# A change to a kernel

A Trainium2 kernel in Tile. Each change is traced through the code before it is run; then its result is given, and at the end why.

## The inputs

From the reference program:

~~~python
D_MODEL = 1024
BATCH = 1
SEQ = 512
DEPTH = 1
DEC_BATCH = 8
DEC_SEQ = 4
PAST_LEN = 1024
PAGE_SIZE = 128
EPS = 1e-6
GLA_HEADS = 4
GLA_DK = D_MODEL // 2 // GLA_HEADS
GLA_DV = D_MODEL // GLA_HEADS
GLA_RANK = 16
GLA_TAU = 16.0
GLA_CHUNK = 64
GLA_SCALE = GLA_DK ** -0.5
DSW_GROUPS = ((128, 1), (512, 4), (2048, 16))
DSW_N_GROUPS = len(DSW_GROUPS)
DSW_HEADS = 4
DSW_HEAD_DIM = 64
DSW_SCALE = DSW_HEAD_DIM ** -0.5
BAND_BLOCK = 128
ROPE_THETA = 10000.0
D_FF = -(-8 * D_MODEL // (3 * 256)) * 256
GLA_QK_W = GLA_HEADS * GLA_DK
GLA_V_W = GLA_HEADS * GLA_DV
DSW_W = DSW_N_GROUPS * DSW_HEADS * DSW_HEAD_DIM
DSW_OUT_W = DSW_HEADS * DSW_HEAD_DIM
IN_SIZES = (GLA_QK_W, GLA_QK_W, GLA_V_W, GLA_V_W, GLA_RANK, DSW_W, DSW_W, DSW_W, D_MODEL, D_MODEL)
IN_W = sum(IN_SIZES)
IN_OFFSETS = tuple(int(o) for o in np.cumsum(IN_SIZES)[:-1])
kernel_name = "gla_dilated_window_hybrid_adaln_step"
_drawn_inputs = setup_inputs
def setup_inputs(seed: int = 0) -> dict:
    key = jax.random.key(seed)
    ks = jax.random.split(key, 24)
    nrm = lambda k, shape, scale: jax.random.normal(k, shape, jnp.float32) * scale
    D = D_MODEL
    kv_shape = lambda win: (DEPTH, DEC_BATCH, min(win, PAST_LEN), 2, DSW_HEADS, DSW_HEAD_DIM)
    return {
        "x_prompt": nrm(ks[0], (BATCH, SEQ, D), 1.0),
        "x_sample": nrm(ks[1], (DEC_BATCH, DEC_SEQ, D), 1.0),
        "state_gla": nrm(ks[2], (DEPTH, DEC_BATCH, GLA_HEADS, GLA_DK, GLA_DV), 1.0),
        "cache_kv_w128": nrm(ks[3], kv_shape(DSW_GROUPS[0][0]), 1.0),
        "cache_kv_w512": nrm(ks[4], kv_shape(DSW_GROUPS[1][0]), 1.0),
        "cache_kv_w2048": nrm(ks[5], kv_shape(DSW_GROUPS[2][0]), 1.0),
        "c_prompt": nrm(ks[6], (BATCH, D), 1.0),
        "c_sample": nrm(ks[7], (DEC_BATCH, D), 1.0),
        "norm1_g": 1.0 + nrm(ks[8], (DEPTH, D), 0.05),
        "norm2_g": 1.0 + nrm(ks[9], (DEPTH, D), 0.05),
        "w_ada": nrm(ks[10], (DEPTH, D, 6 * D), 0.5 * D ** -0.5),
        "b_ada": nrm(ks[11], (DEPTH, 6 * D), 0.02),
        "w_in": nrm(ks[12], (DEPTH, D, IN_W), D ** -0.5),
        "b_in": nrm(ks[13], (DEPTH, IN_W), 0.02),
        "w_alpha2": nrm(ks[14], (DEPTH, GLA_RANK, GLA_QK_W), GLA_RANK ** -0.5),
        "b_alpha2": nrm(ks[15], (DEPTH, GLA_QK_W), 0.1),
        "gla_norm_g": 1.0 + nrm(ks[16], (DEPTH, GLA_DV), 0.05),
        "w_proj_a": nrm(ks[17], (DEPTH, GLA_V_W, D), GLA_V_W ** -0.5),
        "w_proj_b": nrm(ks[18], (DEPTH, DSW_OUT_W, D), DSW_OUT_W ** -0.5),
        "w_out": nrm(ks[19], (DEPTH, D, D), D ** -0.5),
        "w_up": nrm(ks[20], (DEPTH, D, 2 * D_FF), D ** -0.5),
        "w_down": nrm(ks[21], (DEPTH, D_FF, D), D_FF ** -0.5),
        "normf_g": 1.0 + nrm(ks[22], (D,), 0.05),
    }
def setup_inputs(seed=0):
    import zlib
    import numpy as np
    out = dict(_drawn_inputs(seed))
    spreads = {}
    factors = {'norm2_g': 4.054, 'gla_norm_g': 8.0}
    for name, (base, spread) in spreads.items():
        noise = np.random.default_rng([zlib.crc32(name.encode()), seed]).standard_normal(out[name].shape)
        drawn = base * np.exp(spread * noise) if base else spread * noise
        out[name] = __import__('jax').numpy.asarray(drawn.astype(out[name].dtype))
    for name, factor in factors.items():
        out[name] = (out[name] * factor).astype(out[name].dtype)
    return out
~~~

## The kernel

This version passes the check below. Parts that the changes do not touch are left out, as marked.

~~~python
from contextlib import ExitStack
import numpy as np
import concourse.bass as bass
from concourse import mybir
F32 = mybir.dt.float32
F32R = mybir.dt.float32r
AF = mybir.ActivationFunctionType
ALU = mybir.AluOpType
AX = mybir.AxisListType
PSUM = bass.MemoryType.PSUM
D = 1024
NP = 512
NB = 8
NS = 4
T = NP + NB * NS
NH = T // 2
KD = D // 128
DFF = 2816
KF = DFF // 128
PAST = 1024
EPS = 1e-6
OFF = dict(gq=0, gk=512, gv=1024, gr=2048, glr=3072, dq=3088, dk=3856, dv=4624, ga=5392, gb=6416)
NEG = -1.0e30
FT = {}
# ... lines 25 to 27 left out
NFT = len(FT)
CA = {}
# ... lines 30 to 35 left out
NA = _o
CB = ["cos", "sin", "wal4", "glrw", "bvs", "glam", "m12", "pm0", "pm1", "bvg0", "bvg1", "bvd0", "bvd1"]
NRAW = 2112
GB_ORDER = [("gb", m) for m in range(6)] + [("pb", 0), ("pb", 1), ("gb", 6), ("pb", 2), ("pb", 3), ("gb", 7)]
GB_ORDER += [("pb", m) for m in range(4, 8)]
def up_order():
    seq = []
    for m in range(KF):
        seq += [("u1", m), ("u2", m)]
    return seq
def _tables():
    f = np.float32
    half = 32
    inv = (10000.0 ** (-(np.arange(half, dtype=f) / f(half)).astype(np.float64))).astype(f)
    pos = np.concatenate([np.arange(NP, dtype=f), np.tile(PAST + np.arange(NS, dtype=f), NB)])
    ang = (pos[:, None] * inv[None, :]).astype(f).astype(np.float64)
    c, s = np.cos(ang).astype(f).T, np.sin(ang).astype(f).T
    cos = np.concatenate([c, c, c, c], 0)
    sin = np.concatenate([-s, s, -s, s], 0)
    return cos, sin
def prep(inp):
    f = np.float32
    inp = {k: np.asarray(v) for k, v in inp.items()}
    W = inp["w_in"][0]
    A = {}
    x = np.concatenate([inp["x_prompt"][0], inp["x_sample"].reshape(NB * NS, D)], 0)
    A["xT"] = np.ascontiguousarray(x.T.reshape(KD, 128, T))
    def slab(w):
        k, n = w.shape
        return w.reshape(k // 128, 128, n).transpose(1, 0, 2).reshape(128, -1)
    def ft(n, i):
        return W[:, OFF[n] + 128 * i: OFF[n] + 128 * (i + 1)]
# ... lines 68 to 101 left out
    def adap(c0, c1):
        pcs.append(slab(np.concatenate([wa[:, c0:c0 + 128], wa[:, c1:c1 + 128]], 1)))
# ... lines 104 to 113 left out
    def put(n, v):
        a, b = CA[n]
        ca[:v.shape[0], a:b] = v.reshape(v.shape[0], -1)
# ... lines 117 to 151 left out
    put("gms", np.tile(gms, (4, 1)))
# ... lines 153 to 170 left out
    def putb(n, v, c0=0):
        i = CB.index(n)
        cb[i, :v.shape[0], c0:c0 + v.shape[1]] = v
# ... lines 174 to 208 left out
    def kT(cache):
        k = cache[0][:, :, 0]
        r = k.shape[1]
        return k.reshape(NB, r, 2, 2, 64).transpose(3, 4, 0, 2, 1).reshape(128, NB, 2, r)
    def vv(cache):
        return cache[0][:, :, 1].reshape(NB, -1, 256)
# ... lines 215 to 228 left out
    A["rest"] = np.ascontiguousarray(c2[0].reshape(NB, 64, 16, 512)[:, :, 4:])
    return A
OUTS = {
    "y": (KD, 128, T), "sp": (4, 128, 256),
    "kp0": (2, 128, 128), "kp1": (2, 128, 512), "kp2": (2, 128, 512),
    "vp0": (128, 256), "vp1": (128, 4, 256), "vp2": (128, 4, 256),
    "ss": (4, 128, 2048),
    "kn0": (128, NB * 2, 128), "kn1": (4, 128, 16, 128), "kn2": (2, 128, 2080),
    "vn0": (4, 124, 512), "vn1": (4, 127, 2048), "vn2": (4, 64, 2048), "vnew": (96, 256),
    "rest": (NB, 64, 12, 512),
}
def finish(o):
    y = o["y"].reshape(D, T).T
    yp = np.ascontiguousarray(y[:NP]).reshape(1, NP, D)
    ys = np.ascontiguousarray(y[NP:]).reshape(NB, NS, D)
    sp = o["sp"].reshape(1, 1, 4, 128, 256)
    def kp(a):
        n = a.shape[2]
        return a.reshape(4, 64, n).transpose(2, 0, 1)
    def vp(a):
        return a.reshape(NP, 4, 64)
    kvp = [np.stack([kp(o["kp%d" % g]), vp(o["vp%d" % g]) if g else o["vp0"].reshape(128, 4, 64)], 1)[None, None]
           for g in range(3)]
    ss = o["ss"].transpose(1, 0, 2).reshape(128, NB, 4, 256).transpose(1, 2, 0, 3)[None]
    vnew = o["vnew"].reshape(3, NB, NS, 4, 64)
    def kb(a):
        r = a.shape[-1]
        return a.reshape(2, 64, NB, 2, r).transpose(2, 4, 3, 0, 1).reshape(NB, r, 4, 64)
    kn0 = kb(o["kn0"].reshape(128, NB, 2, 128))
    vn0 = o["vn0"].reshape(4, 124, 2, 256).transpose(0, 2, 1, 3).reshape(NB, 124, 4, 64)
    kv0 = np.stack([kn0, np.concatenate([vn0, vnew[0]], 1)], 2)[None]
    k1 = o["kn1"].transpose(1, 0, 2, 3).reshape(128, NB, 2, 4, 128).transpose(0, 1, 2, 4, 3).reshape(128, NB, 2, 512)
    v1 = o["vn1"].reshape(4, 127, 2, 4, 256).transpose(0, 2, 1, 3, 4).reshape(NB, 508, 4, 64)
    kv1 = np.stack([kb(k1), np.concatenate([v1, vnew[1]], 1)], 2)[None]
    k2 = o["kn2"].transpose(1, 0, 2).reshape(128, NB, 2, 4, 65)
    k2 = kb(np.ascontiguousarray(k2.transpose(0, 1, 2, 4, 3)).reshape(128, NB, 2, 260)).reshape(NB, 65, 4, 4, 64)
    v2 = o["vn2"].reshape(4, 64, 2, 4, 256).transpose(0, 2, 1, 3, 4).reshape(NB, 64, 4, 4, 64)
    rest = o["rest"].reshape(NB, 64, 12, 2, 4, 64)
    used = np.stack([k2[:, :64], v2], 3)
    old = np.concatenate([used, rest], 2).reshape(NB, 1024, 2, 4, 64)
    new = np.stack([k2[:, 64], vnew[2]], 2)
    kv2 = np.concatenate([old, new], 1)[None]
    return (yp, ys, sp, kvp[0], kvp[1], kvp[2], ss, kv0, kv1, kv2)
class Body:
    def __init__(self, tc, I, O):
        self.tc, self.nc, self.I, self.O = tc, tc.nc, I, O
        self.lanes = [[], [], []]
        self.late = []
        self.nid = 0
    def t2(self, name="t", dt=F32, pool=None):
        self.nid += 1
        return (pool or self.heap).tile([128, T], dt, tag="t2", name="%s_%d" % (name, self.nid))
    def kv(self, name="kv"):
        self.nid += 1
        return self.kvp.tile([128, NRAW], F32, tag="kv", name="%s_%d" % (name, self.nid))
    def mm(self):
        self.nid += 1
        return self.pmm.tile([128, 2, 512], F32, tag="mm", name="mm_%d" % self.nid)
    def sd(self):
        self.nid += 1
        return self.psd.tile([128, 512], F32, tag="sd", name="sd_%d" % self.nid)
    def c(self, n):
        a, b = CA[n]
        return self.ca[:, a:b]
    def bias(self, n, i):
        j = CA["bft"][0] + FT[(n, i)]
        return self.ca[:, j:j + 1]
    def nbias(self, n, i):
        j = FT[(n, i)]
        return self.nb[:, j:j + 1]
    def cbt(self, n, w=T):
        t = self.t2(n)
        self.nc.sync.dma_start(t[:, :w], self.I["cb"][CB.index(n)][:, :w])
        return t
    def tick(self, n=1):
        for _ in range(n):
            self.pump()
    def pump(self, lanes=None):
        for l in lanes or range(len(self.lanes)):
            q = self.lanes[l]
            while q:
                try:
                    next(q[0])
                    break
                except StopIteration:
                    q.pop(0)
        late, self.late = self.late, []
        for n, fn in late:
            if n <= 0:
                fn()
            else:
                self.late.append((n - 1, fn))
    def drain(self, l):
        while self.lanes[l]:
            self.pump((l,))
    def later(self, fn, n=1):
        self.late.append((n, fn))
    def store(self, dst, src, n=1):
        self.later(lambda: self.nc.sync.dma_start(dst, src), n)
    def act_set(self, i):
        nc = self.nc
        nc.scalar.add_instruction(mybir.InstLoadActFuncSet(name=nc.get_next_instruction_name(), act_func_set_id=i,
                                                           ins=[], outs=[]))
    def w_init(self):
        self.raw = {}
        self.chunks = {}
        self.npiece = 0
        self.nchunk = 0
        self.pos = 0
        self.total = self.I["wst"].shape[0]
    def w_dma(self, upto):
        while self.npiece < min(upto, self.total):
            self.nid += 1
            t = self.rawp.tile([128, 2048], F32, tag="raw", name="raw_%d" % self.npiece)
            self.nc.sync.dma_start(t, self.I["wst"][self.npiece])
            self.raw[self.npiece] = t
            self.npiece += 1
    def w_split(self, upto):
        while self.nchunk <= min(upto, 2 * self.total - 1):
            c = self.nchunk
            p = c // 2
            self.w_dma(p + 1)
            src = self.raw[p][:, (c % 2) * 1024:(c % 2 + 1) * 1024]
            hi = self.hip.tile([128, 1024], F32R, tag="hi", name="hi_%d" % c)
            lo = self.hip.tile([128, 1024], F32R, tag="lo", name="lo_%d" % c)
            self.nc.scalar.copy(hi, src)
            self.nc.vector.tensor_sub(lo, src, hi)
            self.chunks[c] = (hi, lo)
            self.chunks.pop(c - 4, None)
            self.nchunk += 1
            if c % 2 == 1:
                self.raw.pop(p - 3, None)
                self.w_dma(p + 3)
    def w_heap(self, n):
        assert self.pos % 8 == 0
        assert self.nchunk * 8 <= self.pos + 8
        out = []
        b = self.pos
        self.pos += n
        while b < self.pos:
            w = min(4, self.pos - b)
            c, o = divmod(b, 8)
            if c in self.chunks:
# ... lines 372 to 380 left out
            if b % 16 == 0:
                self.w_dma(b // 16 + 2)
        self.nchunk = max(self.nchunk, -(-self.pos // 8))
        return out
    def w_get(self, n):
        b = self.pos
        self.pos += n
        c, o = divmod(b, 8)
        assert (b + n - 1) // 8 == c
        self.w_split(c + 1)
        hi, lo = self.chunks[c]
        return hi[:, o * 128:(o + n) * 128], lo[:, o * 128:(o + n) * 128]
    @staticmethod
    def halves(ps):
        return [ps[:, 0, :NH], ps[:, 1, :NH]]
    def mm_k(self, outs, w, x, first, last):
        wh, wl = w
        xh, xl = x
        nc = self.nc
        for h in range(2):
            nc.tensor.matmul(outs[h], lhsT=wh, rhs=xh[:, h * NH:(h + 1) * NH], start=first, stop=False)
        for h in range(2):
            nc.tensor.matmul(outs[h], lhsT=wh, rhs=xl[:, h * NH:(h + 1) * NH], start=False, stop=False)
        for h in range(2):
            nc.tensor.matmul(outs[h], lhsT=wl, rhs=xh[:, h * NH:(h + 1) * NH], start=False, stop=last)
    def fm_tile(self, X, ws=None):
        ps = self.mm()
        outs = self.halves(ps)
        n = len(X)
        for k in range(n):
            self.mm_k(outs, ws[k] if ws else self.w_get(1), X[k], k == 0, k == n - 1)
        return ps
    @staticmethod
    def two(t):
        return t[:, :].rearrange("p (h n) -> p h n", h=2)
    def split(self, src, name, pool=None):
        hi = self.t2(name + "h", F32R, pool)
        lo = self.t2(name + "l", F32R, pool)
        self.nc.scalar.copy(hi, src)
        self.nc.vector.tensor_sub(lo, src, hi)
        return hi, lo
    def ada_load(self, p):
        t = self.kv("ada")
        self.nc.sync.dma_start(t[:, :2048], self.I["wada"][p])
        return t
    def ada_mm(self, w, psum):
        nc = self.nc
        pa = psum()
        c = self.csil
        for k in range(KD):
            j = k % 4
            nc.tensor.matmul(pa[32 * j:32 * j + 32, :256], lhsT=c[:, 32 * k:32 * k + 32],
                             rhs=w[:, 256 * k:256 * k + 256], start=(k < 4), stop=(k >= 4))
        sb = self.sm.tile([128, 256], F32, tag="adasb", name="adasb_%d" % self.bump(), bufs=2)
        nc.scalar.copy(sb, pa[:, :256])
        return sb, pa
    def ada_sum(self, t):
        sb, pa = t
        nc = self.nc
        sel = self.c("sel")
        nc.tensor.matmul(pa[:, 256:265], lhsT=sb[:, 0:128], rhs=sel, start=True, stop=True)
        nc.tensor.matmul(pa[:, 272:281], lhsT=sb[:, 128:256], rhs=sel, start=True, stop=True)
        return pa[:, 256:288]
    def ada_shift_scale(self, po, A, B, ng, ish, isc, t):
        nc = self.nc
        ba, b1 = self.c("bada"), self.b1
        nc.vector.tensor_scalar(B[:, t, :], po[:, 0:9], ba[:, 8 * ish + t:8 * ish + t + 1], None, op0=ALU.add)
        nc.vector.tensor_scalar(A[:, t, :], po[:, 16:25], b1[:, 8 * isc + t:8 * isc + t + 1], ng[:, t:t + 1],
                                op0=ALU.add, op1=ALU.mult)
    def ada_gate(self, po, G, ig, t):
        nc = self.nc
        ba = self.c("bada")
        for e in range(2):
            i = 8 * ig + t + e
            nc.vector.tensor_scalar(G[:, t + e, :], po[:, 16 * e:16 * e + 9], ba[:, i:i + 1], None, op0=ALU.add)
# ... lines 456 to 475 left out
    def bc(self, v):
        return v.unsqueeze(2).to_broadcast([128, 8, 4])
    def modulate(self, dst, src, A, B, t, c0=0, c1=T):
        nc = self.nc
        e = min(c1, NP)
        nc.scalar.activation(dst[:, c0:e], src[:, c0:e], AF.Identity, bias=B[:, t, 0:1], scale=A[:, t, 0:1])
        if c1 == T:
            s3 = src[:, NP:T].rearrange("p (b s) -> p b s", s=4)
            d3 = dst[:, NP:T].rearrange("p (b s) -> p b s", s=4)
            nc.vector.tensor_mul(d3, s3, self.bc(A[:, t, 1:9]))
            nc.vector.tensor_add(d3, d3, self.bc(B[:, t, 1:9]))
    def rstd(self, psh, scale, eps):
        nc = self.nc
        r = self.t2("rstd")
        for h in range(2):
            nc.scalar.activation(r[:, h * NH:(h + 1) * NH], psh[h], AF.Ln, bias=eps, scale=scale)
        nc.scalar.activation(r, r, AF.Exp, scale=-0.5)
        return r
    def run(self):
        nc, tc, I, O = self.nc, self.tc, self.I, self.O
        with ExitStack() as es:
            P = lambda **k: es.enter_context(tc.tile_pool(**k))
# ... lines 498 to 503 left out
            with ExitStack() as em:
                Q = lambda **k: em.enter_context(tc.tile_pool(**k))
# ... lines 506 to 514 left out
    def startup(self):
        nc, I = self.nc, self.I
        self.w_init()
        self.ca = self.cp.tile([128, NA], F32, name="ca")
# ... lines 519 to 523 left out
        def load(k):
            if k % 5 < 2:
                ada[k] = self.kv("ada")
            else:
                ada[k] = self.rawp.tile([128, 2048], F32, tag="raw", name="ada_%d" % self.bump())
            nc.sync.dma_start(ada[k][:, :2048], I["wada"][k])
            ws[k] = self.t2("ws")
            nc.sync.dma_start(ws[k][:, :384], I["ws"][k])
        for k in range(5):
            load(k)
        self.ones = self.cp.tile([128, 128], F32, name="ones")
        nc.vector.memset(self.ones, 1.0)
        self.eps = self.cp.tile([128, 2], F32, name="eps")
        nc.vector.memset(self.eps[:, 0:1], EPS)
        nc.vector.memset(self.eps[:, 1:2], EPS * 128.0)
        self.b1 = self.cp.tile([128, 48], F32, name="b1")
        nc.vector.tensor_scalar_add(self.b1, self.c("bada"), 1.0)
        self.csil = self.cp.tile([128, 256], F32, name="csil")
# ... lines 542 to 547 left out
        mk = lambda n: self.cp.tile([128, 8, 9], F32, name=n)
        self.A2, self.B2, self.G1, self.G2 = mk("A2"), mk("B2"), mk("G1"), mk("G2")
        A, B = mk("A1"), mk("B1")
        self.hs = self.cp.tile([128, KD, 32], F32, name="hs")
        self.dec = self.cp.tile([128, 4, 8], F32, name="dec")
        self.fac = self.cp.tile([128, 4, 3, 8], F32, name="fac")
        nc.gpsimd.memset(self.fac, 1.0)
        self.h = []
        with self.tc.tile_pool(name="pstart", bufs=1, space=PSUM) as pp:
            acc = lambda: pp.tile([128, 2, 512], F32, tag="acc", bufs=3, name="acc_%d" % self.bump())
            s1 = lambda: pp.tile([128, 512], F32, tag="s1", bufs=2, name="s1_%d" % self.bump())
# ... lines 559 to 561 left out
            def warm(n):
                for _ in range(n):
                    nc.tensor.matmul(pw[:, 0, :128], lhsT=self.ones, rhs=self.ones, start=True, stop=True)
            warm(34)
            sq = [self.t2("sq") for _ in range(KD)]
# ... lines 567 to 572 left out
            for h in range(2):
                nc.tensor.matmul(ps[:, h, :NH], lhsT=self.ones, rhs=ss[:, h * NH:(h + 1) * NH], start=True, stop=True)
            r = self.rstd(self.halves(ps), 1.0 / D, self.eps[:, 0:1])
            wsp = {}
            def early(k):
                (nc.gpsimd if k % 3 == 2 else nc.vector).tensor_mul(x[k], x[k], r)
                wk = ws.pop(k)
                wh, wl = self.t2("wsh", F32R), self.t2("wsl", F32R)
                nc.scalar.copy(wh[:, :384], wk[:, :384])
                nc.gpsimd.tensor_sub(wl[:, :384], wk[:, :384], wh[:, :384])
                wsp[k] = (wh, wl)
            def prep(k, t):
                self.ada_shift_scale(self.ada_sum(t), A, B, self.c("n1g"), 0, 1, k)
                self.modulate(x[k], x[k], A, B, k)
                self.h.append(self.split(x[k], "h"))
                nc.gpsimd.tensor_copy(self.hs[:, k, :], x[k][:, NP:T])
# ... lines 589 to 596 left out
            for k in range(KD):
# ... lines 598 to 608 left out
                for m in range(3):
                    self.mm_k(self.halves(accs[m]), (wh[:, 128 * m:128 * m + 128], wl[:, 128 * m:128 * m + 128]),
                              self.h[k], k == 0, k == KD - 1)
                    if m == 1:
                        t = self.ada_mm(ada.pop(k + 2), s1) if k + 2 < KD else None
            self.w_split(0)
            p2 = [s1(), s1()]
            w = self.gw[0]
# ... lines 617 to 622 left out
            for m in range(3):
                self.kd[m] = self.evac_bias(accs[m], "gk", m)
            self.w_split(1)
            self.lr = self.t2("lr")
            for h in range(2):
                nc.scalar.activation(self.lr[:, h * NH:(h + 1) * NH], p2[h][:, :NH], AF.Identity, bias=self.c("glrb"))
    def bump(self):
        self.nid += 1
        return self.nid
    def evac_bias(self, ps, n, i):
        t = self.t2(n)
        self.nc.scalar.activation(self.two(t), ps[:, :, :NH], AF.Identity, bias=self.bias(n, i))
        return t
    def gates(self):
# ... lines 637 to 645 left out
        for hd in range(4):
            b2 = self.c("ba2")[:, hd:hd + 1]
            ab, mn = self.t2("ab"), self.t2("mn")
            for h in range(2):
                z = self.sd()
                nc.tensor.matmul(z[:, :NH], lhsT=wal[:, 128 * hd:128 * hd + 128], rhs=lr[:, h * NH:(h + 1) * NH],
                                 start=True, stop=True)
                sl = slice(h * NH, (h + 1) * NH)
                nc.scalar.activation(ab[:, sl], z[:, :NH], AF.Abs, bias=b2)
# ... lines 655 to 684 left out
    def gla_head(self, hd):
# ... lines 686 to 695 left out
        for j in range(4):
            s = 128 * j
            nc.tensor.matmul(pa[:, s:s + 64], lhsT=kd[:, s:s + 128], rhs=qg[:, s:s + 64], start=True, stop=True)
            nc.tensor.matmul(pa[:, s + 64:s + 128], lhsT=km[:, s:s + 128], rhs=qg[:, s + 64:s + 128], start=True, stop=True)
        att = self.t2("att")
        nc.vector.tensor_mul(att[:, :NP].rearrange("p (j c) -> p j c", j=4), pa[:, :].rearrange("p (j c) -> p j c", j=4),
                             self.glam[:, 0:128].unsqueeze(1).to_broadcast([128, 4, 128]))
        pq = self.sd()
        nc.tensor.matmul(pq[r, :128], lhsT=kl[:, NP:T], rhs=ident, start=True, stop=True)
        nc.tensor.matmul(pq[r, 128:160], lhsT=kd[:, NP:T], rhs=qg[:, NP:T], start=True, stop=True)
        nc.scalar.copy(self.kls[r, :], pq[r, :128])
        nc.vector.tensor_mul(self.ats[r, :], pq[r, 128:160], self.c("gms")[r, :])
# ... lines 708 to 712 left out
        S = {}
# ... lines 714 to 716 left out
        for j in range(4):
            nc.tensor.matmul(us[j // 2][:, o(j)], lhsT=klt[:, 128 * j:128 * j + 128], rhs=v(j), start=True, stop=True)
        for j in range(4):
            u, t = us[j // 2][:, o(j)], st[j // 2][:, o(j)]
# ... lines 721 to 728 left out
        for half in range(2):
            ps = self.sd()
            hs = slice(128 * half, 128 * half + 128)
            for j in range(4):
                c = slice(128 * j, 128 * j + 128)
                nc.tensor.matmul(ps[:, c], lhsT=v(j)[:, hs], rhs=att[:, c], start=True, stop=(j == 0))
                if j:
                    nc.tensor.matmul(ps[:, c], lhsT=S[j][:, hs], rhs=qp[:, c], start=False, stop=True)
            self.o[2 * hd + half] = self.t2("o")
            nc.scalar.copy(self.o[2 * hd + half][:, :NP], ps)
        self.qg[hd] = None
        yield
    def s0_load(self, i):
        t = self.kv("s0")
        self.nc.sync.dma_start(t[:, :2048], self.I["s0"][i])
        return t
    def gla_sample(self):
# ... lines 746 to 750 left out
        for i in range(4):
            cur = nxt
            nxt = self.s0_load(i + 1) if i < 3 else None
            for bb in range(2):
                b = 2 * i + bb
                for hd in range(4):
                    nc.tensor.matmul(acc[32 * hd:32 * hd + 32, :256], lhsT=self.qgbd[:, hd, b, :],
                                     rhs=cur[:, (bb * 4 + hd) * 256:(bb * 4 + hd + 1) * 256], start=(b == 0), stop=False)
            yield
        for hd in range(4):
            r = slice(32 * hd, 32 * hd + 32)
            nc.tensor.matmul(acc[r, :256], lhsT=self.ats[r, :], rhs=self.vs[r, :], start=False, stop=True)
        ot = self.sm.tile([128, 256], F32, tag="osT", name="osT", bufs=1)
        nc.scalar.copy(ot, acc[:, :256])
# ... lines 765 to 775 left out
    def gla_state(self):
        nc = self.nc
        def load(n):
            hd, half = divmod(n, 2)
            ts = []
            for i in (2 * half, 2 * half + 1):
                t = self.t2("s0")
                src = self.I["s0"][i].rearrange("p (b h v) -> p b h v", b=2, h=4)[:, :, hd, :]
                nc.sync.dma_start(t[:, :512].rearrange("p (b v) -> p b v", b=2), src)
                ts.append(t)
            return ts
# ... lines 787 to 795 left out
        nc.vector.tensor_sub(vl, self.vs, vh)
        yield
        for hd in range(4):
            r = slice(32 * hd, 32 * hd + 32)
            for q, (a, b) in enumerate(((kh, vh), (kh, vl), (kl, vh))):
                d = slice(32 * q, 32 * q + 32)
                nc.scalar.copy(ks[d, 128 * hd:128 * hd + 128], a[r, :])
                nc.scalar.copy(vs[hd // 2][d, 256 * (hd % 2):256 * (hd % 2) + 256], b[r, :])
            if hd == 1:
                yield
        mb = self.c("mb")
        def masked(n):
            hd, half = divmod(n, 2)
            km = self.t2("klm", F32R)
            nc.gpsimd.tensor_mul(km[0:96, :512].rearrange("p (b k) -> p b k", b=4),
                                 ks[0:96, 128 * hd:128 * hd + 128].unsqueeze(1).to_broadcast([96, 4, 128]),
                                 mb[0:96, 4 * half:4 * half + 4].unsqueeze(2).to_broadcast([96, 4, 128]))
            return km
        km = masked(0)
        yield
        for n in range(8):
            hd, half = divmod(n, 2)
            cur, kc = nxt, km
            if n < 7:
                nxt, km = load(n + 1), masked(n + 1)
            for i in range(2):
                u = self.sd()
                for bb in range(2):
                    nc.tensor.matmul(u[:, 256 * bb:256 * bb + 256], lhsT=kc[0:96, 256 * i + 128 * bb:256 * i + 128 * bb + 128],
                                     rhs=vs[hd // 2][0:96, 256 * (hd % 2):256 * (hd % 2) + 256], start=True, stop=True)
                for bb in range(2):
                    b = 4 * half + 2 * i + bb
                    s = cur[i][:, 256 * bb:256 * bb + 256]
                    nc.vector.scalar_tensor_tensor(out=s, in0=s, scalar=self.dec[:, hd, b:b + 1],
                                                   in1=u[:, 256 * bb:256 * bb + 256], op0=ALU.mult, op1=ALU.add)
                dst = self.O["ss"][2 * half + i].rearrange("p (b h v) -> p b h v", b=2, h=4)[:, :, hd, :]
                self.store(dst, cur[i][:, :512].rearrange("p (b v) -> p b v", b=2), 0)
            yield
    def v_sample_k(self, pa, k, b, n):
        j = k % 4
        raw = self.raw[b // 16][:, (b % 16) * 128:(b % 16) * 128 + n]
        self.nc.tensor.matmul(pa[32 * j:32 * j + 32, :n], lhsT=self.hs[:, k, :], rhs=raw, start=(k < 4), stop=(k >= 4))
    def gv_slice(self, n):
        nc = self.nc
        bv = self.cbt("bvg%d" % n, 512)
        pa = self.sd()
        ps = [self.mm(), self.mm()]
        for k in range(KD):
            wh, wl = self.w_get(4)
            self.v_sample_k(pa, k, self.pos - 4, 512)
            if k in (1, 3, 5):
                self.pump()
            for tt in range(4):
                out = ps[tt // 2][:, tt % 2, :]
                xh, xl = (t[:, 128 * tt:128 * tt + 128] for t in self.h[k])
                nc.tensor.matmul(out, lhsT=xh, rhs=wh, start=(k == 0), stop=False)
                nc.tensor.matmul(out, lhsT=xh, rhs=wl, start=False, stop=False)
                nc.tensor.matmul(out, lhsT=xl, rhs=wh, start=False, stop=(k == KD - 1))
        for tt in range(4):
            t = self.t2("v")
            nc.vector.tensor_add(t[:, :512], ps[tt // 2][:, tt % 2, :], bv[:, :512])
            self.v[n].append(t)
        sb = self.t2("vsp")
        nc.scalar.copy(sb[:, :512], pa)
        self.pump()
        q = self.sd()
        for e in range(2):
            hd = 2 * n + e
            r = slice(32 * hd, 32 * hd + 32)
            nc.tensor.matmul(q[r, :256], lhsT=self.c("sel32"), rhs=sb[:, 256 * e:256 * e + 256], start=True, stop=True)
        r = slice(64 * n, 64 * n + 64)
        nc.vector.tensor_add(self.vs[r, :], q[r, :256], self.bvs[r, 0:256])
    def dv_group(self, g):
        nc = self.nc
        pa = self.sd()
        ps = [self.mm(), self.mm()]
        for k in range(KD):
            wh, wl = self.w_get(2)
            self.v_sample_k(pa, k, self.pos - 2, 256)
            if k == 3:
                self.pump()
            for tt in range(4):
                out = ps[tt // 2][:, tt % 2, :256]
                sl = slice(128 * tt, 128 * tt + 128) if g == 0 else slice(tt, NP, 4)
                xh, xl = (t[:, sl] for t in self.h[k])
                nc.tensor.matmul(out, lhsT=xh, rhs=wh, start=(k == 0), stop=False)
                nc.tensor.matmul(out, lhsT=xh, rhs=wl, start=False, stop=False)
                nc.tensor.matmul(out, lhsT=xl, rhs=wh, start=False, stop=(k == KD - 1))
        bv = self.bvd[g // 2][:, 256 * (g % 2):256 * (g % 2) + 256]
        va = []
        for i in range(2):
            t = self.t2("va")
            nc.vector.tensor_add(t[:, :512].rearrange("p (t v) -> p t v", t=2), ps[i][:, :, :256],
                                 bv.unsqueeze(1).to_broadcast([128, 2, 256]))
            va += [t[:, 0:256], t[:, 256:512]]
            if g > 0:
                self.store(self.O["vp%d" % g][:, 2 * i:2 * i + 2, :], t[:, :512].rearrange("p (t v) -> p t v", t=2))
        if g == 0:
            self.store(self.O["vp0"], va[3])
        self.va.append(va)
        sb = self.t2("vsp")
        nc.scalar.copy(sb[:, :256], pa[:, :256])
        self.pump()
        self.pump((0,))
        q = self.sd()
        r = slice(32 * g, 32 * g + 32)
        nc.tensor.matmul(q[r, :256], lhsT=self.c("sel32"), rhs=sb[:, :256], start=True, stop=True)
        nc.vector.tensor_add(self.vsd[r, :], q[r, :256], self.bvs[r, 256:512])
    def rope(self, ps, n, g, pair):
        nc = self.nc
        b = self.bias(n, 2 * g + pair)
        qs = self.t2("qs")
        for q in range(4):
            s = q ^ 1
            nc.scalar.activation(self.two(qs)[32 * q:32 * q + 32], ps[32 * s:32 * s + 32, :, :NH], AF.Identity,
                                 bias=b[32 * s:32 * s + 32])
        out = self.t2("rope")
        nc.vector.scalar_tensor_tensor(out=self.two(out), in0=ps[:, :, :NH], scalar=b, in1=self.two(self.cos),
                                       op0=ALU.add, op1=ALU.mult)
        nc.gpsimd.tensor_mul(qs, qs, self.sin)
        nc.vector.tensor_add(out, out, qs)
        i = 2 * g + pair
        dst = self.qsm if n == "dq" else self.ksm
        nc.gpsimd.tensor_copy(dst[:, i, :], out[:, NP:T])
        if n == "dk":
            if g == 0:
                self.store(self.O["kp0"][pair], out[:, 384:512])
            else:
                self.store(self.O["kp%d" % g][pair], out[:, :512])
        return out
    def attn_pair(self, pair):
        nc = self.nc
        ident = self.c("ident")
        P = {}
        mx = self.sm.tile([128, 2, 12], F32, tag="mx", name="mx%d" % pair, bufs=1)
        own = self.glam[:, 128:256]
        both = self.glam[:, 256:512]
        for e in range(2):
            r = slice(64 * e, 64 * e + 64)
            q0, k0 = self.q[0][pair], self.k[0][pair]
            A, B = self.sd(), self.sd()
            nc.tensor.matmul(A[:, 0:128], lhsT=q0[r, 0:128], rhs=k0[r, 0:128], start=True, stop=True)
            nc.tensor.matmul(A[:, 128:384], lhsT=q0[r, 128:256], rhs=k0[r, 0:256], start=True, stop=True)
            for i in range(2):
                nc.tensor.matmul(B[:, 256 * i:256 * i + 256], lhsT=q0[r, 128 * (i + 2):128 * (i + 3)],
                                 rhs=k0[r, 128 * (i + 1):128 * (i + 3)], start=True, stop=True)
            pa, pb = self.t2("pA"), self.t2("pB")
            nc.vector.tensor_add(pa[:, :384], A[:, :384], self.glam[:, 128:512])
# ... lines 944 to 950 left out
            for g in (1, 2):
                qq, kk = self.q[g][pair], self.k[g][pair]
                C = self.sd()
                for i in range(4):
                    nc.tensor.matmul(C[:, 128 * i:128 * i + 128], lhsT=qq[r, i:NP:4], rhs=kk[r, i:NP:4],
                                     start=True, stop=True)
                pc = self.t2("pC")
                m = self.m12[:, 128 * (g - 1):128 * g]
# ... lines 959 to 971 left out
        M = self.t2("M")
# ... lines 973 to 979 left out
        for i in range(4):
            nc.tensor.matmul(ps[:, 2 * i:2 * i + 2], lhsT=M[0:2, 128 * i:128 * i + 128], rhs=self.c("negi")[0:2, :],
                             start=True, stop=True)
            nc.tensor.matmul(ps[:, 8 + 2 * i:10 + 2 * i], lhsT=M[0:2, i:NP:4], rhs=self.c("negi")[0:2, :],
                             start=True, stop=True)
        nm = self.sm.tile([128, 16], F32, tag="nm", name="nm%d" % pair, bufs=1)
        nc.vector.tensor_copy(nm, ps[:, :16])
        PT = {}
        for e in range(2):
            def ex(t, c0, c1, col):
                nc.scalar.activation(t[:, c0:c1], t[:, c0:c1], AF.Exp, scale=0.125, bias=nm[:, col + e:col + e + 1])
# ... lines 991 to 1037 left out
    def attn_sample(self):
        nc, I, O = self.nc, self.I, self.O
        ident = self.c("ident")
        qbd = [self.cm.tile([128, 32, 32], F32, tag="bd", name="qbd%d" % p, bufs=2) for p in range(2)]
        for p in range(2):
            nc.gpsimd.memset(qbd[p], 0.0)
        def set_q(g):
            for p in range(2):
                for e in range(2):
                    r = slice(64 * e, 64 * e + 64)
                    nc.gpsimd.tensor_copy(qbd[p][r, :, 2 * p + e], self.qsm[r, 2 * g + p, :])
        def new_k(dst, g, b0, nb):
            for p in range(2):
                nc.gpsimd.tensor_copy(dst(p), self.ksm[:, 2 * g + p, 4 * b0:4 * (b0 + nb)].rearrange("p (b s) -> p b s", s=4))
# ... lines 1052 to 1118 left out
        M = self.sm.tile([128, 3, 8], F32, tag="sM", name="sM", bufs=1)
# ... lines 1120 to 1126 left out
        den = self.sm.tile([128, 3, 8], F32, tag="sden", name="sden", bufs=1)
# ... lines 1128 to 1136 left out
        dmr = self.sm.tile([128, 8, 4], F32, tag="dmr", name="dmr", bufs=1)
        nc.vector.tensor_mul(dmr, self.c("dm").unsqueeze(1).to_broadcast([128, 8, 4]),
                             den[:, 0, :].unsqueeze(2).to_broadcast([128, 8, 4]))
        pnc = self.sm.tile([128, 96], F32, tag="pnc", name="pnc", bufs=1)
# ... lines 1141 to 1171 left out
        def load_v(i):
            a, b_, c_ = self.t2("vg0"), self.kv("vg1"), self.kv("vg2")
            nc.sync.dma_start(a[:, :512], I["vg0"][i])
            nc.sync.dma_start(b_[:, :2048], I["vg1"][i])
            nc.sync.dma_start(c_[0:64, :2048], I["vg2"][i])
            return a, b_, c_
# ... lines 1178 to 1180 left out
        for i in range(4):
            v0, v1, v2 = cur
            acc = self.sd()
            for bb in range(2):
                b = 2 * i + bb
                o = slice(256 * bb, 256 * bb + 256)
                cb = slice(128 * (b % 4), 128 * (b % 4) + 128)
                nc.tensor.matmul(acc[:, o], lhsT=pT[0, b // 4][:, cb], rhs=v0[:, o], start=True, stop=False)
                nc.tensor.matmul(acc[:, o], lhsT=pn[b // 4][0:96, cb], rhs=self.vsd[0:96, :], start=False, stop=False)
                for g, vv, kk in ((1, v1, 128), (2, v2, 64)):
                    for s in range(4):
                        lhsT = pT[g, b // 4][0:kk, 128 * (b % 4) + 32 * s:128 * (b % 4) + 32 * s + 32]
                        nc.tensor.matmul(acc[32 * s:32 * s + 32, o], lhsT=lhsT,
                                         rhs=vv[0:kk, (4 * bb + s) * 256:(4 * bb + s + 1) * 256],
                                         start=False, stop=(g == 2))
            nc.sync.dma_start(O["vn0"][i], v0[4:128, :512])
            nc.sync.dma_start(O["vn1"][i], v1[1:128, :2048])
# ... lines 1198 to 1206 left out
            for bb in range(2):
                for p in range(2):
                    nc.tensor.matmul(ps[:, 8 * p + 4 * bb:8 * p + 4 * bb + 4],
                                     lhsT=am[:, 256 * bb + 128 * p:256 * bb + 128 * p + 128], rhs=self.c("rsel"),
                                     start=True, stop=True)
            for p in range(2):
                nc.vector.tensor_copy(self.ob[p][:, NP + 8 * i:NP + 8 * i + 8], ps[:, 8 * p:8 * p + 8])
            yield
    def ob_split(self):
        self.obs = [self.split(self.ob[p], "ob") for p in range(2)]
        self.ob = None
    def gla_norm(self, hd):
# ... lines 1219 to 1225 left out
        for h in range(2):
            nc.tensor.matmul(ps[h][:, :NH], lhsT=self.ones, rhs=s0[:, h * NH:(h + 1) * NH], start=True, stop=True)
        r = self.rstd([p[:, :NH] for p in ps], 1.0 / 256, self.eps[:, 1:2])
        for e in range(2):
            nc.gpsimd.tensor_mul(self.o[2 * hd + e], self.o[2 * hd + e], r)
        yield
    def gla_out(self, j):
        nc = self.nc
        g = self.gr.pop(j)
        e = self.t2("e")
        nc.scalar.activation(e, g, AF.Sigmoid)
        nc.vector.scalar_tensor_tensor(out=g, in0=self.o[j], scalar=self.c("glag")[:, j % 2:j % 2 + 1], in1=g,
                                       op0=ALU.mult, op1=ALU.mult)
        nc.vector.tensor_mul(e, e, g)
        self.oa[j] = self.split(e, "oa")
        self.o[j] = None
    def gla_outs(self, js):
        for n, j in enumerate(js):
            self.gla_out(j)
            if n % 2 == 1 or n >= 4:
                yield
    def sig_evac(self, ps, n, i):
        e = self.t2("sg")
        self.nc.scalar.activation(self.two(e), ps[:, :, :NH], AF.Sigmoid, bias=self.bias(n, i))
        return e
    def mixers(self):
        nc, I, O = self.nc, self.I, self.O
        L0, L1, L2 = self.lanes
        L0.append(self.gates())
        self.pump()
        self.qg, self.gp = {}, {}
        self.kls = self.cm.tile([128, 128], F32, name="kls")
        self.ats = self.cm.tile([128, 32], F32, name="ats")
        self.vs = self.cm.tile([128, 256], F32, name="vs")
        self.vsd = self.cm.tile([128, 256], F32, name="vsd")
        self.qgbd = self.cm.tile([128, 4, 8, 32], F32, tag="bd", name="qgbd", bufs=2)
        nc.gpsimd.memset(self.qgbd, 0.0)
        self.qsm = self.cm.tile([128, 6, 32], F32, name="qsm")
        self.ksm = self.cm.tile([128, 6, 32], F32, name="ksm")
# ... lines 1265 to 1268 left out
        L2.append(self.ada_rest())
        self.pump()
        self.pump()
        for i in range(4):
            ps = self.fm_tile(self.h)
# ... lines 1274 to 1277 left out
            nc.gpsimd.tensor_copy(self.qgbd[:, i].rearrange("p a (b s) -> p (a b) s", s=4)[:, 0:64:9, :],
                                  t[:, NP:T].rearrange("p (b s) -> p b s", s=4))
            self.pump()
        self.bvs = self.cbt("bvs", 512)
        self.glam = self.cbt("glam", 512)
# ... lines 1283 to 1290 left out
        for pair in range(2):
            for g in range(3):
                for n in ("dk", "dq"):
# ... lines 1294 to 1296 left out
                    if (pair, g, n) == (0, 2, "dk"):
                        L1.append(self.gla_sample())
                    self.pump()
        self.drain(0)
        self.drain(1)
# ... lines 1302 to 1316 left out
        for j in range(8):
            ps = self.fm_tile(self.h)
            self.gr[j] = self.evac_bias(ps, "gr", j)
            self.pump()
            if j == 3:
                self.drain(0)
# ... lines 1323 to 1325 left out
        for m in range(2):
            ps = self.fm_tile(self.h)
            sg[m] = self.sig_evac(ps, "ga", m)
            self.pump()
        assert len(self.oa) == 8
        mpa = {}
        for m in range(8):
# ... lines 1333 to 1335 left out
            mpa[m] = t
            self.pump()
            if 1 <= m < 7:
                ps = self.fm_tile(self.h)
                sg[m + 1] = self.sig_evac(ps, "ga", m + 1)
                self.pump()
        self.oa = None
        self.x = [self.t2("x1") for _ in range(KD)]
        self.mg = []
        prev = None
        for n, m in GB_ORDER:
            if n == "gb":
# ... lines 1348 to 1350 left out
                sg[m] = self.sig_evac(ps, "gb", m)
                self.pump()
                if m == 4:
                    self.drain(0)
# ... lines 1355 to 1370 left out
    COLS = ((0, NH), (NH, T))
    def residual(self, ph, G, m, half):
# ... lines 1373 to 1381 left out
        tmp = self.sm.tile([128, 32], F32, tag="rtmp", name="rtmp_%d" % self.bump(), bufs=2)
# ... lines 1383 to 1385 left out
    def sumsq_add(self, m):
        nc = self.nc
        s = self.t2("sq")
        nc.scalar.activation(s, self.x[m], AF.Square)
        if m == 0:
            self.ssq = s
        else:
            nc.gpsimd.tensor_add(self.ssq, self.ssq, s)
    def sumsq_half(self, m, half):
        nc = self.nc
        c0, c1 = self.COLS[half]
        if half == 0:
            self.sqh[m] = self.t2("sq")
        s = self.sqh[m]
        nc.scalar.activation(s[:, c0:c1], self.x[m][:, c0:c1], AF.Square)
        nc.vector.tensor_add(self.ssq[:, c0:c1], self.ssq[:, c0:c1], s[:, c0:c1])
    def last_two(self, X, w6, w7, G, between):
        ps = {6: self.mm(), 7: self.mm()}
        self.sqh = {}
        for half in range(2):
            for m, ws in ((6, w6), (7, w7)):
                out = ps[m][:, half, :NH]
                self.half_tile(out, X, ws, half)
                if (m, half) == (7, 1):
                    between()
                self.residual(out, G, m, half)
                if half:
                    self.nc.gpsimd.tensor_copy(self.xs[:, m, :], self.x[m][:, NP:T])
                self.sumsq_half(m, half)
                if (m, half) == (6, 1):
                    self.last_rstd(0)
    def last_rstd(self, half):
        nc = self.nc
        c0, c1 = self.COLS[half]
        if half == 0:
            self.rst = self.t2("rst")
        s, r = self.ssq, self.rst
        ps = self.sd()
        nc.tensor.matmul(ps[:, :NH], lhsT=self.ones, rhs=s[:, c0:c1], start=True, stop=True)
        nc.scalar.activation(r[:, c0:c1], ps[:, :NH], AF.Ln, bias=self.eps[:, 0:1], scale=1.0 / D)
        nc.scalar.activation(r[:, c0:c1], r[:, c0:c1], AF.Exp, scale=-0.5)
    def half_tile(self, out, X, ws, half, k0=0, k1=None):
        c0, c1 = self.COLS[half]
        n = len(X)
        for k in range(k0, n if k1 is None else k1):
            (wh, wl), (xh, xl) = ws[k], X[k]
            self.nc.tensor.matmul(out, lhsT=wh, rhs=xh[:, c0:c1], start=(k == 0), stop=False)
            self.nc.tensor.matmul(out, lhsT=wh, rhs=xl[:, c0:c1], start=False, stop=False)
            self.nc.tensor.matmul(out, lhsT=wl, rhs=xh[:, c0:c1], start=False, stop=(k == n - 1))
    def mid(self):
        L0, L1, L2 = self.lanes
        nc = self.nc
        self.xs = self.hs
        ws = {}
        for m in range(6):
            ps = self.fm_tile(self.mg, ws=ws.pop(m, None))
            for h in range(2):
                self.residual(ps[:, h, :NH], self.G1, m, h)
            nc.gpsimd.tensor_copy(self.xs[:, m, :], self.x[m][:, NP:T])
            self.sumsq_add(m)
            if m == 3:
                ws[4] = self.w_heap(KD)
                ws[5] = self.w_heap(KD)
                self.ws3 = self.w_heap(8)
            elif m == 4:
                ws[6] = self.w_heap(KD)
                ws[7] = self.w_heap(KD)
            else:
                if m == 5:
                    self.ws3 += self.w_heap(16)
                    self.act_set(6)
            self.pump()
        self.h2 = [None] * KD
        self.xa = [None] * KD
        self.pend = []
        self.last_two(self.mg, ws[6], ws[7], self.G1, lambda: [self.h2_next(k, 0) for k in range(3)])
        self.mg = None
        self.drain(1)
        self.pump()
    def h2_half(self, k, half):
        nc = self.nc
        c0, c1 = self.COLS[half]
        e = min(c1, NP)
        A, B = self.A2, self.B2
        if half == 0:
            self.h2[k] = (self.t2("h2h", F32R), self.t2("h2l", F32R))
            self.xa[k] = self.t2("h2")
        hi, lo = self.h2[k]
        xa, x = self.xa[k], self.x[k]
        nc.vector.scalar_tensor_tensor(out=xa[:, c0:e], in0=x[:, c0:e], scalar=A[:, k, 0:1], in1=self.rst[:, c0:e],
                                       op0=ALU.mult, op1=ALU.mult)
        nc.scalar.activation(hi[:, c0:e], xa[:, c0:e], AF.Identity, bias=B[:, k, 0:1])
        if half == 1:
            if k == 0:
                xs = self.xs
                v = lambda t: t[:, :, 1:9].unsqueeze(3).to_broadcast([128, KD, 8, 4])
                x4 = xs[:, :, :].rearrange("p k (b s) -> p k b s", s=4)
                nc.gpsimd.tensor_mul(xs, xs, self.rst[:, NP:T].unsqueeze(1).to_broadcast([128, KD, 32]))
                nc.gpsimd.tensor_mul(x4, x4, v(A))
                nc.gpsimd.tensor_add(x4, x4, v(B))
            nc.gpsimd.tensor_copy(hi[:, NP:T], self.xs[:, k, :])
            nc.gpsimd.tensor_sub(lo[:, NP:T], self.xs[:, k, :], hi[:, NP:T])
        def rest():
            nc.vector.scalar_tensor_tensor(out=lo[:, c0:e], in0=xa[:, c0:e], scalar=B[:, k, 0:1], in1=hi[:, c0:e],
                                           op0=ALU.add, op1=ALU.subtract)
        return rest
    def h2_next(self, k, half):
        self.pend.append(self.h2_half(k, half))
        if len(self.pend) > 1:
            self.pend.pop(0)()
    def up_evac(self, n, m, halves, hs=(0, 1)):
        nc = self.nc
        if n == "u1" and hs[0] == 0:
            self.su[m] = self.t2("su")
        t = self.su[m]
        for h in hs:
            sl = slice(h * NH, (h + 1) * NH)
            if n == "u1":
                nc.scalar.activation(t[:, sl], halves[h], AF.Silu)
            else:
                nc.vector.tensor_mul(t[:, sl], halves[h], t[:, sl])
        if n == "u2" and hs[-1] == 1:
            self.act[m] = self.split(self.su.pop(m), "act", self.heap2 if m < 7 else None)
    def ffn(self):
        nc, I, O = self.nc, self.I, self.O
        L0, L1, L2 = self.lanes
        self.act = [None] * KF
        self.su = {}
        uo = up_order()
        ps3 = [[t] for t in self.halves(self.mm()) + [self.mm()[:, 0, :NH]]]
        ws = self.ws3
        for half in range(2):
            for k in range(0 if half else 3, KD):
                self.h2_next(k, half)
            self.pend.pop(0)()
            if half == 1:
                for i in range(3):
                    self.up_evac(*uo[i], ps3[i], (0,))
                    ps3[i].append(self.sd()[:, :NH])
                self.w_split(self.pos // 8 + 1)
            c0, c1 = self.COLS[half]
            seq = [(k, m) for k in range(KD) for m in range(3)]
            seq = [(0, 0), (0, 1), (1, 0), (1, 1), (0, 2), (1, 2)] + seq[6:]
            for k, m in seq:
                hi, lo = self.h2[k]
                wh, wl = ws[3 * k + m]
                out = ps3[m][half]
                nc.tensor.matmul(out, lhsT=wh, rhs=hi[:, c0:c1], start=(k == 0), stop=False)
                nc.tensor.matmul(out, lhsT=wl, rhs=hi[:, c0:c1], start=False, stop=False)
                nc.tensor.matmul(out, lhsT=wh, rhs=lo[:, c0:c1], start=False, stop=(k == KD - 1))
                if (half, k, m) == (0, 2, 0):
                    self.last_rstd(1)
        h2 = self.h2
        self.h2 = self.xa = self.ws3 = None
        self.rst = self.ssq = self.sqh = ws = None
        L0.append(self.copy_rest())
        for i in range(3):
            self.up_evac(*uo[i], ps3[i], (1,))
        for i in range(3, 2 * KF):
            ps = self.fm_tile(h2)
            self.up_evac(*uo[i], self.halves(ps))
            self.pump()
        h2 = None
        act = self.act
        ws = []
        L1.append(self.last_weights(ws))
        for m in range(7):
            ps = self.fm_tile(act)
            for h in range(2):
                self.residual(ps[:, h, :NH], self.G2, m, h)
            self.sumsq_add(m)
            nc.scalar.mul(self.x[m], self.x[m], self.c("nfg")[:, m:m + 1])
            if m == 6:
                self.act_set(6)
            self.pump()
        while any(self.lanes) or self.late:
            self.pump()
        def out(half):
            c0, c1 = self.COLS[half]
            x7 = self.x[7][:, c0:c1]
            nc.scalar.mul(x7, x7, self.c("nfg")[:, 7:8])
            for i in range(8):
                eng = nc.gpsimd if i % 3 == 2 else nc.vector
                eng.tensor_mul(self.x[i][:, c0:c1], self.x[i][:, c0:c1], self.rst[:, c0:c1])
                (nc.scalar if i % 2 and half else nc.sync).dma_start(O["y"][i][:, c0:c1], self.x[i][:, c0:c1])
        pss = [self.mm()[:, 0, :NH] for _ in range(2)]
        self.sqh = {}
        for half in range(2):
            ps = pss[half]
# ... lines 1575 to 1597 left out
    def copy_rest(self):
        for b in range(NB):
            for hf in range(2):
                self.nc.sync.dma_start(self.O["rest"][b, 32 * hf:32 * hf + 32], self.I["rest"][b, 32 * hf:32 * hf + 32])
                yield
def build(tc, I, O):
    Body(tc, I, O).run()
def kernel(**inputs):
    import concourse.bacc as _bacc
    import concourse.tile as _tile
    from concourse.bass_utils import run_bass_kernel_spmd as _run
    nc = _bacc.Bacc("TRN2", target_bir_lowering=False, num_devices=1)
    arrays, I, O = {}, {}, {}
    for name, a in prep(inputs).items():
        arrays["in_%s_dram" % name] = a
        I[name] = nc.dram_tensor("in_%s_dram" % name, a.shape, F32, kind="ExternalInput").ap()
    for name, shape in OUTS.items():
        O[name] = nc.dram_tensor("out_%s_dram" % name, shape, F32, kind="ExternalOutput").ap()
# ... lines 1616 to 1620 left out
~~~

## The check

Each version is built for the chip and then run in the instruction-level simulator with its race detector on. The run must end, and the outputs must be finite and agree with the reference within bounds. A version can fail by a data race, a semaphore race, a deadlock, NaN or inf, wrong values, a read of memory that it has not written, or a refusal by the build. The simulator fills memory that was never written with NaN and refuses most reads of bytes that still belong to an earlier tile. Tile gives a tile its slot at its first write; tiles of one tag take their slots in the order in which the code first writes them, while other ready work may be reordered; a deadlock over slots is found when the kernel is built.

## Change 1, to the kernel above

~~~diff
--- before.py
+++ after.py
@@ -274,6 +274,7 @@
         self.tc, self.nc, self.I, self.O = tc, tc.nc, I, O
         self.lanes = [[], [], []]
         self.late = []
+        self.ahead = True
         self.nid = 0
     def t2(self, name="t", dt=F32, pool=None):
         self.nid += 1
@@ -304,6 +305,8 @@
         for _ in range(n):
             self.pump()
     def pump(self, lanes=None):
+        if self.ahead:
+            self.w_split(self.pos // 8 + 1)
         for l in lanes or range(len(self.lanes)):
             q = self.lanes[l]
             while q:
@@ -1436,6 +1439,7 @@
         L0, L1, L2 = self.lanes
         nc = self.nc
         self.xs = self.hs
+        self.ahead = False
         ws = {}
         for m in range(6):
             ps = self.fm_tile(self.mg, ws=ws.pop(m, None))
@@ -1523,6 +1527,7 @@
                     self.up_evac(*uo[i], ps3[i], (0,))
                     ps3[i].append(self.sd()[:, :NH])
                 self.w_split(self.pos // 8 + 1)
+                self.ahead = True
             c0, c1 = self.COLS[half]
             seq = [(k, m) for k in range(KD) for m in range(3)]
             seq = [(0, 0), (0, 1), (1, 0), (1, 1), (0, 2), (1, 2)] + seq[6:]
~~~

### Trace

1. Hunks in order.
 - `__init__`: new Python flag `self.ahead = True`.
 - `pump`: while the flag is set, `self.w_split(self.pos // 8 + 1)` runs before the lanes. It touches tags `raw`, `hi` and `lo`, a ScalarE copy, a VectorE subtract, sync DMAs, and `nchunk`/`npiece`.
 - `mid`: flag cleared before the first `fm_tile`.
 - `ffn`: flag set again in the half 1 branch, directly after the existing `self.w_split(self.pos // 8 + 1)`.
 No shape, PSUM tile or hand-made semaphore changes.

2. Does `pump` run before `w_init`? `startup` calls `self.w_init()` first among its printed lines, giving `pos=0`, `nchunk=0`. The printed part of `startup` has no `pump`; its left-out lines are not guessed at. It ends with `self.w_split(0)` and `self.w_split(1)`, so `nchunk=2`. The first `pump` in `mixers`, if `pos` is still 0, asks for `w_split(1)`, whose `while self.nchunk <= 1` does nothing.

3. What does the call add in a plain tile loop? `fm_tile` over eight k takes positions 0..7. Each `w_get(1)` computes c=0 and calls `w_split(1)`. Afterwards pos=8, and `pump` calls `w_split(2)`, splitting chunk 2 from piece 1. The next `w_get` has b=8, c=1 and would call the same `w_split(2)`. In a middle trip, pos=80 gives `w_split(11)` in both places. Off a boundary, pos=84 gives `w_split(11)`, already done by the get at 83. The set of chunks and their order stay the same; only the issue point moves, by less than one tile.

4. Can a popped chunk still be wanted? Splitting c pops c-4. When `pump` splits pos//8+1, the dictionary keeps pos//8-2 and later. The next `w_get` needs pos//8. It is present.

5. Inside `gv_slice` the pump sits between a get and its use. With relative positions, k=1 takes 4..7 of chunk 0, `v_sample_k` reads raw, then `pump` at pos=8 splits chunk 2, and only afterwards do the matmuls read `wh, wl` of chunk 0. The pool depth is in the left-out part of `run`. With two slots per tag, `hi_2` would need `hi_0`'s slot, whose last readers are written later. Is that a cycle? Those matmuls need `hi_0`/`lo_0`, written long before, `self.h[k]`, and the already started `ps` banks. None needs `hi_2` or anything after it. The copy is not ready, other ready work goes ahead, and the slot frees. With more slots there is no wait. `dv_group` at k=3 (pos=8 after four gets of 2) has the same shape.

6. Raw pieces: could the moved `w_dma(p + 3)` take the piece that `v_sample_k` reads? In `gv_slice`, `v_sample_k` for the current k precedes `pump`. Take pos=16: `w_split(3)` reads piece 1, pops piece -2 and loads through piece 3. The next raw read is b=16, piece 1, after `w_get` would have made the same loads. No raw read lies between the new and the old issue point. `raw[1]` stays in the dictionary.

7. `w_heap` holds the sharp condition: `assert self.nchunk * 8 <= self.pos + 8`. After an ahead split at an aligned pos, `nchunk = pos//8 + 2`, so the left side is pos+16 and the assertion would fire. `mid` is therefore decisive. Let P be pos on entry, aligned, with `nchunk` = P/8+1. The flag is now off. m=0 makes its gets with `w_split(P/8+1)`: it adds P/8+1, pos=P+8. m=1 adds P/8+2, m=2 adds P/8+3, m=3 adds P/8+4. At m=3, pos=P+32 and `nchunk`=P/8+5, so P+40 <= P+40. The first `w_heap` holds, and the count equals the one without the change. Later `w_heap` calls and `pump` in `mid` are unchanged.

8. `ffn` sets the flag after a split to the same limit. The next pump comes after the tile for i=3; the heap weights are already held in `ws3`. The up loop of 41 tiles follows step 3. In the down loop each tile takes 22 weights: base+22, +44, +66, +88. Only +88 is a multiple of 8, where the pump splits one chunk early; +154 at the end is not. The upper end is bounded by `min(upto, 2 * self.total - 1)`.

9. `last_weights` is left out. A `w_heap` from it at base+88 would trip the assertion; at 22, 44, 66, 110, 132 or 154 the passing version would already fail `self.pos % 8 == 0`. The printed lines do not show such a call, so no fault rests on it.

10. Engines: the copy reads SBUF fp32 on ScalarE, and the subtract has two SBUF inputs both starting at partition 0. The Trainium skill warns of a hang only for inputs in different quadrants. The activation sets do not matter, since copy is in every set.

11. The riskiest new access is the early `hi`/`lo` write ahead of chunk c's matmuls in `gv_slice`, closed by those matmuls depending only on `self.chunks[c]` written before. The heap assertion is closed by `self.ahead = False`, with the unseen `last_weights` as the remaining doubt. The forecast is a pass.

Verdict before the run: it passes the check (chance of passing: 75 in 100).

### Result

The version deadlocked.

~~~text
DeadlockException: Deadlock detected!
Tile hi_29_2923 (needed by I-2925, InstTensorCopy from kernel.py::357) is waiting for a slot of tag 'hi' of pool 'hip' (bufs=2); all of that tag's slots are held by hi_27_2746, hi_28_2841.
Tile sd_363_2940 (needed by I-2943, InstMatmult from kernel.py::943) is waiting for a slot of tag 'sd' of pool 'psd' (bufs=4); all of that tag's slots are held by sd_355_2880, sd_359_2929, sd_360_2930, sd_362_2939.
If the tiles on a line above must be live at the same time, raise bufs= for their tag or give some of them another tag.
  line 1621, in kernel: with _tile.TileContext(nc) as tc:
~~~

## Trying a fix

The message shows two waits: `hi_29` for the slots of `hi_27` and `hi_28`, and `sd_363`, the `B` tile of `attn_pair`, for `sd_355` to `sd_362`. The ids likely place them in one `pump` at k=3 of `dv_group`: `w_split(self.pos // 8 + 1)` asks for chunk 29 while the matmuls on chunk 27 come after the pump. The ScalarE copy waits for them, the PSUM evacuations of the lanes likely stand behind that copy, and the matmuls behind `sd_363`. Step 5 relied on ready work overtaking. The added call in `pump` set it off. A repair can write the last readers of a chunk before its slot is asked for; moving the pump keeps the early split. `gv_slice` has the same slip. The unseen `last_weights` might call `w_heap`, whose assertion an early split could break, so as a precaution the flag goes off there as in `mid`.

~~~diff
--- before.py
+++ after.py
@@ -847,6 +847,4 @@
             wh, wl = self.w_get(4)
             self.v_sample_k(pa, k, self.pos - 4, 512)
-            if k in (1, 3, 5):
-                self.pump()
             for tt in range(4):
                 out = ps[tt // 2][:, tt % 2, :]
@@ -855,4 +853,6 @@
                 nc.tensor.matmul(out, lhsT=xh, rhs=wl, start=False, stop=False)
                 nc.tensor.matmul(out, lhsT=xl, rhs=wh, start=False, stop=(k == KD - 1))
+            if k in (1, 3, 5):
+                self.pump()
         for tt in range(4):
             t = self.t2("v")
@@ -876,6 +876,4 @@
             wh, wl = self.w_get(2)
             self.v_sample_k(pa, k, self.pos - 2, 256)
-            if k == 3:
-                self.pump()
             for tt in range(4):
                 out = ps[tt // 2][:, tt % 2, :256]
@@ -885,4 +883,6 @@
                 nc.tensor.matmul(out, lhsT=xh, rhs=wl, start=False, stop=False)
                 nc.tensor.matmul(out, lhsT=xl, rhs=wh, start=False, stop=(k == KD - 1))
+            if k == 3:
+                self.pump()
         bv = self.bvd[g // 2][:, 256 * (g % 2):256 * (g % 2) + 256]
         va = []
@@ -1554,4 +1554,5 @@
         act = self.act
         ws = []
+        self.ahead = False
         L1.append(self.last_weights(ws))
         for m in range(7):
~~~

Each early split now follows every printed reader of the chunk whose slot it takes, so the copy waits only on earlier matmuls. Lane work moves by twelve matmuls that open no tile, so slot order and counts stay. The down loop returns to the passing version's chunk counts before any `w_heap`. The remaining risk is a left-out place that holds weights across a pump, or a raw slot asked for earlier; a pass is likely. Chance of passing: 84 in 100.

The patched version passed the check.

The run confirms that the build ends and the outputs agree; the patched version was not run on a chip. The moved pumps cure the fault and keep the early splits there. The new `self.ahead = False` in `ffn` gives up the early split at base+88 of the down loop. It guesses at the left-out `last_weights`, and no run tested it or the `gv_slice` move alone. The printed code shows no other place to mend.

## Why change 1 failed

A slot is freed only when all its readers are done. The message gives two slots for `hi`, so the split of chunk c+2 waits for the readers of chunk c. Writing that split ahead of them is not by itself a cycle. It becomes one when those readers, through work written in between, come to wait for the blocked split. The message shows the two waits; the links between them are inferred from the order of the code, since the yields of the lanes are partly left out. Before the change, only the following `w_get` asked for that split, after those matmuls, so a pump between a get and its use was harmless.

On a chip. The build stops while the instructions are being ordered, so no program exists and nothing reaches a chip.

The trace in hindsight. Step 5 found the exact place and closed it wrongly. It assumed "other ready work goes ahead, and the slot frees". It looked only at what the matmuls read, and never followed the rest of that pump: lane generators that take more `sd` tiles, with TensorE work written ahead of the chunk's own matmuls and evacuations written behind the blocked copy and subtract. `pa = self.sd()` already holds one `sd` slot until after the k loop.

The order could be read from the printed code: `w_split` comes first in `pump`, the lanes next, and the consuming matmuls after it. Step 4 checked that the dictionary kept the chunk, which says nothing about the pool's slots. Step 11 named the right kind of access as the riskiest, though in `gv_slice`, and then closed it with the same argument as step 5. The `w_heap` count in step 7 holds.

To carry over. When a prefetch is moved into a routine that also emits other work, check at each call site that all readers of the slot it will reuse are already written. If they are not, follow every tag and engine that the intervening work shares with those readers before trusting reordering.
